# A change to a kernel

A Trainium2 kernel in raw Bass. Each change is traced through the code before it is run; then its result is given, and at the end why.

## The inputs

From the reference program:

~~~python
D_MODEL = 1024
BATCH = 1
SEQ = 512
DEPTH = 1
DEC_BATCH = 8
DEC_SEQ = 8
PAST_LEN = 4096
PAGE_SIZE = 128
N_META = 16
D_MIX = D_MODEL
N_HEADS_DN = 4
DK = 128
DV = 128
DK_TOT = N_HEADS_DN * DK
DV_TOT = N_HEADS_DN * DV
QKV_DIM = 2 * DK_TOT + DV_TOT
SHORT_CONV = 4
CHUNK = 64
C_CONV = D_MIX - DV_TOT
CONV_WIDTH = 31
D_FF = 2816
D_IN = QKV_DIM + DV_TOT + 2 * N_HEADS_DN + 2 * C_CONV
EPS = 1e-6
kernel_name = 'hybrid_gdn_conformer_conv_decoder_step'
_drawn_inputs = setup_inputs
def setup_inputs(seed: int = 0) -> dict:
    key = jax.random.key(seed)
    ks = jax.random.split(key, 25)
    f32 = jnp.float32
    nrm = lambda i, shape, scale: jax.random.normal(ks[i], shape, f32) * scale
    gain = lambda i, shape: 1.0 + 0.05 * jax.random.normal(ks[i], shape, f32)
    a_log = jnp.log(jax.random.uniform(ks[13], (DEPTH, N_HEADS_DN), f32, 1.0, 16.0))
    dt = jnp.exp(jax.random.uniform(ks[14], (DEPTH, N_HEADS_DN), f32, math.log(1e-3), math.log(1e-1)))
    dt_bias = dt + jnp.log(-jnp.expm1(-dt))
    return {
        'x_prompt': nrm(0, (BATCH, SEQ, D_MODEL), 1.0),
        'x_sample': nrm(1, (DEC_BATCH, DEC_SEQ, D_MODEL), 1.0),
        'state_delta': nrm(2, (DEPTH, DEC_BATCH, N_HEADS_DN, DK, DV), 0.5),
        'state_qkv_conv': nrm(3, (DEPTH, DEC_BATCH, SHORT_CONV - 1, QKV_DIM), 1.0),
        'state_conv': nrm(4, (DEPTH, DEC_BATCH, CONV_WIDTH - 1, C_CONV), 1.0),
        'meta_tokens': nrm(5, (N_META, D_MODEL), 1.0),
        'ffn1_norm': gain(6, (DEPTH, D_MODEL)),
        'ffn1_w1': nrm(7, (DEPTH, D_MODEL, D_FF), D_MODEL ** -0.5),
        'ffn1_w3': nrm(8, (DEPTH, D_MODEL, D_FF), D_MODEL ** -0.5),
        'ffn1_w2': nrm(9, (DEPTH, D_FF, D_MODEL), D_FF ** -0.5),
        'mix_norm': gain(10, (DEPTH, D_MODEL)),
        'w_in': nrm(11, (DEPTH, D_MODEL, D_IN), D_MODEL ** -0.5),
        'qkv_conv_w': nrm(12, (DEPTH, SHORT_CONV, QKV_DIM), SHORT_CONV ** -0.5),
        'a_log': a_log,
        'dt_bias': dt_bias,
        'o_norm': gain(15, (DEPTH, DV)),
        'conv_w': nrm(16, (DEPTH, CONV_WIDTH, C_CONV), CONV_WIDTH ** -0.5),
        'conv_b': nrm(17, (DEPTH, C_CONV), 0.02),
        'conv_norm': gain(18, (DEPTH, C_CONV)),
        'w_out': nrm(19, (DEPTH, D_MIX, D_MODEL), D_MIX ** -0.5),
        'ffn2_norm': gain(20, (DEPTH, D_MODEL)),
        'ffn2_w1': nrm(21, (DEPTH, D_MODEL, D_FF), D_MODEL ** -0.5),
        'ffn2_w3': nrm(22, (DEPTH, D_MODEL, D_FF), D_MODEL ** -0.5),
        'ffn2_w2': nrm(23, (DEPTH, D_FF, D_MODEL), D_FF ** -0.5),
        'final_norm': gain(24, (D_MODEL,)),
    }
def setup_inputs(seed=0):
    import zlib
    import numpy as np
    out = dict(_drawn_inputs(seed))
    spreads = {}
    factors = {'o_norm': 3.228, 'conv_b': 4.252, 'conv_norm': 2.72, 'ffn2_norm': 3.381}
    for name, (base, spread) in spreads.items():
        noise = np.random.default_rng([zlib.crc32(name.encode()), seed]).standard_normal(out[name].shape)
        drawn = base * np.exp(spread * noise) if base else spread * noise
        out[name] = __import__('jax').numpy.asarray(drawn.astype(out[name].dtype))
    for name, factor in factors.items():
        out[name] = (out[name] * factor).astype(out[name].dtype)
    return out
~~~

## The kernel

This version passes the check below. Parts that the changes do not touch are left out, as marked.

~~~python
from contextlib import ExitStack
import numpy as np
import concourse.bass as bass
from concourse import mybir
F32 = mybir.dt.float32
F32R = mybir.dt.float32r
ACT = mybir.ActivationFunctionType
ALU = mybir.AluOpType
P = 128
HALF_P = P // 2
BLOCK = P // 4
D = 1024
KT = D // P
SEQ_LEN, N_META = 512, 16
L = SEQ_LEN + N_META
NB, LB = 8, 8
TOK = L + NB * LB
FOURTH = TOK // 4
HALF = TOK // 2
LATE = N_META
# ... lines 21 to 29 left out
H = 4
NQ = 3 * H
NC_ = 4
# ... lines 33 to 47 left out
        self.last = at == len(PARTS) - 1
        self.base = U_FFN1 if stage == 0 else U_FFN2
# ... lines 50 to 66 left out
        self.part, self.i = part, i
# ... lines 68 to 73 left out
        self.last = i == part.n - 1
# ... lines 75 to 88 left out
        for part in FFN[stage][1:]:
# ... lines 90 to 100 left out
        for part in FFN[stage][1:]:
# ... lines 102 to 119 left out
QW = -(-QE // 8) * 8
# ... lines 121 to 124 left out
MAIN = N_META + NB * LB
TILES = [(0, MAIN)] + [(MAIN + 128 * t, 128) for t in range(4)]
NT = len(TILES)
NG = 1 + NB
# ... lines 129 to 140 stand in the diff
    return [step for step in delta_schedule() if step not in AHEAD[engine]]
# ... lines 142 to 148 stand in the diff
        "q": [("prep", t, i) for t in (1, 3) for i in range(7)],
        "t": [("tok", t, i) for t in range(1, NT) for i in range(2)],
        "a": chain[0] + chain[2] + chain[4],
        "b": chain[1] + chain[3],
        "s": [("scan", t, i) for t in range(1, NT) for i in range(7)],
        "f": [("first", 0, i) for i in range(1, 11)],
        "g": [("states", half, hd) for hd in range(H) for half in range(2)],
        "z": [("silu", i, 0) for i in range(H + NC_)],
        "c": [("cast", c, 0) for c in range(NC_)],
# ... lines 158 to 163 stand in the diff
    return [next(queue[n]) for n in ORDER]
VEC = {}
_at = 0
for _n, _w in (("ffn1_norm", 8), ("mix_norm", 8), ("ffn2_norm", 8), ("final_norm", 8), ("qkv_conv_w", NQ * SC),
               ("conv_w", NC_ * CW), ("conv_b", NC_), ("conv_norm", NC_), ("o_norm", 1), ("dt_bias", H),
               ("a_log", H), ("w_ba", KT * 2 * H)):
    VEC[_n] = slice(_at, _at + _w)
    _at += _w
NV = _at
# ... lines 173 to 179 stand in the diff
QUARTERS = tuple(slice(BLOCK * i, BLOCK * (i + 1)) for i in range(4))
def shape_masks():
    m = np.zeros((P, NM), np.float32)
# ... lines 183 to 187 left out
    m[:, MASK["incl"]] = s <= c
    m[:, MASK["neg"]] = np.where(s <= c, 0.0, -1e30)
    m[:, MASK["incl4"]] = (s <= c) & same
    m[:, MASK["neg4"]] = np.where((s <= c) & same, 0.0, -1e30)
    m[:, MASK["same4"]] = same
    for l in range(5):
# ... lines 194 to 202 stand in the diff
    m[:, MASK["ident32"]] = s % BLOCK == c[:, 0:BLOCK]
    m[:, MASK["group"]] = seq[:, None] == np.arange(NG)[None, :]
    return m
X_PIECES = [(0, 1), (1, 2), (2, 3), (3, 4), (4, 6), (6, 8)]
WARM = 12
W_PIECES = [(0, 2), (2, 4), (4, 8)]
P_OUT, S_SEQ = P - (CW - 1), 3
BLOCKS = [("p", P_OUT * b, min(P, CP - P_OUT * b), MAIN - N_META + P_OUT * b, min(P_OUT, L - P_OUT * b))
# ... lines 211 to 234 left out
def transform_tables():
    m = np.zeros((P, NDFT), np.float32)
    for kind, n, outs, copies in (("p", P, P_OUT, 1), ("s", CS, LB, S_SEQ)):
        fwd, tap_a, tap_b, back_a, back_b = transform(n, outs)
        for name, part in (("fwd", fwd), ("back_a", back_a), ("back_b", back_b)):
            at = DFT[f"{name}_{kind}"].start
            rows, cols = part.shape
            for i in range(copies):
                m[rows * i:rows * (i + 1), at + cols * i:at + cols * (i + 1)] = part
        for name, part in (("tap_a", tap_a), ("tap_b", tap_b)):
            m[:CW, DFT[f"{name}_{kind}"]] = np.tile(part, (1, copies))
    return m
def build(nc, weights, x_t, vecs, masks, dfts, hist_q, hist_c, states, y_t, new_state, last_q, last_c):
    ctx = ExitStack()
    with ctx:
        def sb(name, shape, dt=F32, where=ctx):
            return where.enter_context(nc.sbuf_tensor(name, shape, dt))
        def sem(name):
            return ctx.enter_context(nc.semaphore(name))
# ... lines 254 to 260 left out
        xoc_lo = sb("xoc_lo", [P, NC_, QW], F32R, overlay)
# ... lines 262 to 281 left out
        for q in (1, 2):
            x_norm[q - 1] = under([P, 2, KT // 2, HALF], f"x_norm{q}")
            t_hi[q] = sb(f"t{q}_hi", quarter, F32R, overlay)
# ... lines 285 to 290 stand in the diff
        xoc_hi = sb("xoc_hi", [P, NC_, TOK], F32R, overlay)
        u_first, kg_first = [sb(f"d_{n}_first", [P, H, P], F32, overlay) for n in ("u", "kg")]
# ... lines 293 to 312 left out
        w_hi = sb("w_hi", [P, 4, KT, P], F32R, zone)
        w_lo = sb("w_lo", [P, 4, KT, P], F32R, zone)
# ... lines 315 to 328 left out
        G_B, B_B, E_, _ = [ring(n, 2) for n in ("g_b", "beta_b", "decay", "spare")]
        AT, T1, XY = [[None, None] for _ in range(3)]
# ... lines 331 to 335 left out
        XY[0] = sb("d_inv0", [P, 2, H, P], F32, zone)
# ... lines 337 to 344 left out
        tap_spec = {kind + part: sb(f"tap_spec_{kind}{part}", [P, NC_ * P], F32, zone2) for kind in "ps" for part in "ab"}
# ... lines 346 to 353 left out
        S = sb("S", [P, H, NG, P], F32, zone2)
        z = sb("z", [P, H, TOK], F32, zone2)
        ctx.enter_context(zone2)
        ps = ctx.enter_context(nc.psum_tensor("ps", [P, 4, 2, 512], F32))
        def bank(j):
            return ps[:, j // 2, j % 2, :]
        def heads(j, n):
# ... lines 361 to 363 left out
        def m(name, n=P, i=0):
            a = MASK[name].start + i * P
            return mask[0:n, a:a + n]
        def chain_at(t):
            p = t % 2
            return p, 2 * p, 2 * p + 1, LVO[t] - t // 2
        def u_of(t):
            return U_[t % 2] if t else u_first
        def kg_of(t):
# ... lines 373 to 382 stand in the diff
            return bank(j)[:, 0:H * BLOCK].rearrange("p (h c) -> p h c", h=H)
        def x_blocks(t):
            return XY[t % 2][:, 0, :, 0:BLOCK]
        def y_blocks(t):
            return XY[t % 2][:, 0, :, BLOCK:2 * BLOCK]
        def x_half(t):
# ... lines 389 to 397 stand in the diff
        def side_banks(t):
            return (2 * t, 2 * t + 1) if t < 2 else (4, 5)
        def qkv_tile(i):
            return qo[:, i, :] if i < H else kv[:, i - H, :]
        def d(name, rows=P, cols=None):
# ... lines 403 to 417 left out
        def over_heads(ap, n):
            return ap.unsqueeze(1).to_broadcast([n, H, ap.shape[1]])
# ... lines 420 to 433 left out
        x_hi_ready = sem("x_hi_ready"); x_ready = sem("x_ready")
# ... lines 435 to 442 left out
        link_s = sem("dve_link")
# ... lines 444 to 456 left out
        s["y_first"] = [sem(f"y_first{p}") for p in range(2)]
# ... lines 458 to 461 left out
        y_ready = sem("y_out_ready"); y_gain = sem("y_gain")
        out_s = sem("out_s"); state_out = sem("state_out")
        block = ctx.enter_context(nc.Block())
# ... lines 465 to 475 left out
        def piece(which, use, first, n=1):
# ... lines 477 to 496 left out
        def square_place(k, lo=0, stage=0):
# ... lines 498 to 501 left out
        def both(slot, lo=0):
# ... lines 503 to 508 left out
        def _(sp):
            def load_x(q):
                k0, k1 = X_PIECES[q]
                sp.dma_start(h[:, k0:k1], x_t[:, k0:k1]).then_inc(x_in[q], 16)
            def load_pieces(j):
                k0, k1 = W_PIECES[j]
# ... lines 515 to 594 left out
        def _(pe):
            def first_pair():
                def pass_over(k, w, x, n, ready):
                    for u in range(2):
                        ready(u)
                        for half in range(2):
                            last = nc.tensor.matmul(ps[:, u, half, 0:HALF], w[:, u, k, :],
                                                    x[:, k, half * HALF:(half + 1) * HALF],
                                                    start=(k == 0 and n == 0), stop=(k == KT - 1 and n == 2),
                                                    skip_group_check=True)
# ... lines 605 to 799 left out
            def mm(out, lhsT, rhs, start=True, stop=True):
                return nc.tensor.matmul(out, lhsT, rhs, start=start, stop=stop, skip_group_check=True)
            ident = m("ident")
# ... lines 803 to 811 left out
            def window_in(b):
                kind, at, rows, out, cols = BLOCKS[b]
# ... lines 814 to 821 left out
            def window_spec(b):
                kind, at, rows, out, cols = BLOCKS[b]
# ... lines 824 to 828 left out
            def window_out(b):
                kind, at, rows, out, cols = BLOCKS[b]
# ... lines 831 to 877 left out
            def tok(t, i):
# ... lines 879 to 898 left out
            def prep(t, i):
# ... lines 900 to 913 left out
                if i == 4:
                    pe.wait_ge(s["qk_normed"], t + 1)
                    if t >= 3:
                        pe.wait_ge(s["att_ready"], t)
# ... lines 918 to 941 left out
            def start(t, i):
                c0, n = TILES[t]
                cols = slice(c0, c0 + n)
                p, a, b, base = chain_at(t)
                if i == 0:
                    pe.wait_ge(s["qk_normed"], t + 1)
                    if t < 2:
                        pe.wait_ge(s["d_diff"], t + 1)
                        pe.wait_ge(s["eg_ready"], t + 1)
                    elif t == 2:
                        pe.wait_ge(s["y_ready"][0][0], LEVELS[0] - 1)
                    else:
                        pe.wait_ge(s["nwt_ready"], t - 2)
# ... lines 955 to 986 stand in the diff
                    for hd in range(H):
                        for r, low_r in (QUARTERS[0:2], QUARTERS[2:4]):
# ... lines 989 to 995 stand in the diff
                l, q = lq
# ... lines 997 to 1013 stand in the diff
                    for hd in range(H):
                        for r, low_r in (QUARTERS[0:2], QUARTERS[2:4]):
# ... lines 1016 to 1028 stand in the diff
            def end(t, i):
                n = TILES[t][1]
                p, a, b, base = chain_at(t)
                if t == 0:
                    return
                pe.wait_ge(s["y_ready"][p][0], base + LEVELS[t] - 1)
# ... lines 1035 to 1042 left out
            def scan(t, i):
                n = TILES[t][1]
                p = t % 2
                if i == 0:
                    pe.wait_ge(s["nwt_ready"], t)
                    pe.wait_ge(s["s_ready"], t)
                    if t == 1:
                        pe.wait_ge(s["s4_ready"], H)
# ... lines 1051 to 1058 stand in the diff
                    pe.wait_ge(s["att_ready"], t + 1)
                    if t > 1:
                        pe.wait_ge(s["o_log"], t)
                    for hd in range(H):
                        mm(heads(7, n)[:, hd, :], S[:, hd, 0, :], EG[:, (t + 1) % 4][:, hd, 0:n], stop=False)
                        last = mm(heads(7, n)[:, hd, :], VN[0:n, hd, :], ATT[t % 4][0:n, hd, 0:n], start=False)
                    last.then_inc(s["o_ps"], 1)
                    for hd in range(H):
                        last = mm(bank(6)[:, hd * P:(hd + 1) * P], KG[p][0:n, hd, :], VN[0:n, hd, :])
                    last.then_inc(s["s_ps"], 1)
                if i == 4:
# ... lines 1070 to 1095 stand in the diff
                return mm(out[:, :, a:n0], S[:, hd, gi, :], EG[:, 0:2, hd, a:n0])
            def state_heads(half, hd):
                if hd == 0 and half == 0:
# ... lines 1099 to 1106 left out
            def first(_, i):
                n = n0
                if i == 2:
                    pe.wait_ge(s["vnt_ready"], 1)
                    pe.wait_ge(s["os_ready"], 1)
                    for hd in range(H):
                        last = nc.tensor.transpose(bank(6)[0:n, hd * P:(hd + 1) * P],
                                                   work[:, 3, hd * n:(hd + 1) * n], ident)
# ... lines 1115 to 1124 stand in the diff
                    pe.wait_ge(s["att_ready"], 1)
                    for hd in range(H):
                        last = mm(heads(6, n)[:, hd, :], VN[0:n, hd, :], ATT[0][0:n, hd, 0:n])
                    last.then_inc(s["att4_ps"], 1)
                    for hd in range(H):
                        last = mm(bank(7)[:, hd * P:(hd + 1) * P], kg_of(0)[0:N_META, hd, :], VN[0:N_META, hd, :])
                    last.then_inc(s["s_ps"], 1)
                if i == 5:
                    pe.wait_ge(s["osq_ready"], 1)
                    mm(heads(6, n), ones[:], h4(work[:, 3, :], n)).then_inc(s["on_ps"], 1)
                if i >= 7:
# ... lines 1136 to 1141 left out
                        pe.wait_ge(s["s4_ready"], hd)
                    for half in range(2):
                        last = mm(bank(6 + half), kg_of(0)[0:n, hd, :], VX[hd % 2][:, 512 * half:512 * (half + 1)])
# ... lines 1145 to 1151 stand in the diff
            w_half = half_of(LATE)
            for u in range(8):
                j = u % 4
# ... lines 1155 to 1162 left out
                for k in list(range(4, 8) if u >= 2 else ()) + list(range(4)):
# ... lines 1164 to 1166 left out
                    for r, (w, x) in enumerate(((w_hi, xh), (w_hi, xl), (w_lo, xh))):
                        for half in range(2):
                            a = LATE + half * w_half
                            last = nc.tensor.matmul(ps[:, OUT_SLOT[j], half, 0:w_half], w[:, j, k, :], x[:, kk, a:a + w_half],
                                                    start=(u >= 2 and k == 4 and r == 0), stop=(k == 3 and r == 2),
                                                    skip_group_check=True)
                last.then_inc(unit_done, 1)
            ffn(1, 16)
            def tail_unit(k, q):
                part, cols = FFN[1][-1], tail_cols(q)
                hi, low = down_unit(part, k // 2)
# ... lines 1178 to 1200 left out
        def _(act):
# ... lines 1202 to 1209 left out
            def down_hi(part, v):
# ... lines 1211 to 1214 left out
                rows = 2 * part.n
# ... lines 1216 to 1263 left out
            def half_cast(q, stage):
# ... lines 1265 to 1269 left out
                elif q[0] == "B":
                    rows, half = {"B11": (0, 0), "B21": (4, 0), "B22": (4, 1)}[q]
# ... lines 1272 to 1345 left out
            def hi_piece(u, j):
                k0, k1 = W_PIECES[j]
# ... lines 1348 to 1411 left out
            def between(i):
# ... lines 1413 to 1417 left out
                if 1 <= i < 1 + NBLK:
                    b = i - 1
                    rows = BLOCKS[b][2]
# ... lines 1421 to 1512 left out
            nc.scalar.activation(two(ssum[:]), ps[:, 3, :, 0:HALF], ACT.Ln, bias=eps[:]).then_inc(c_factor, 1)
            def prep(t, i):
# ... lines 1515 to 1517 left out
                if i == 3:
# ... lines 1519 to 1527 left out
                    nc.scalar.activation(EG[:, e][:, :, 0:n], heads(b0, n), ACT.Exp).then_inc(s["eg_ready"], 1)
            norm_squares(4)
            norm_factors(3, 4, 5, lambda: prep(0, 3))
# ... lines 1531 to 1555 stand in the diff
            def low(t, lq):
                l, q = lq
                p, a, b, base = chain_at(t)
                if l >= 5:
                    act.wait_ge(s["t1_ps"][p][q], base + l)
                if l == 5:
                    nc.scalar.copy(t_blocks(t), block_cols(a)).then_inc(s["t1_ready"][p][q], 1)
                if l == 6:
                    nc.scalar.copy(T1[p][HALF_P:P, :, 0:HALF_P], half_cols(a)[HALF_P:P]).then_inc(s["t1_ready"][p][q], 1)
            def up(t, lq):
                l, q = lq
                p, a, b, base = chain_at(t)
                if l >= 5:
                    act.wait_ge(s["p_ps"][p][q], base + l)
                if l == 5:
                    for r, low_r in (QUARTERS[0:2], QUARTERS[2:4]):
                        last = nc.scalar.activation(inverse(t)[r, :, low_r], block_cols(b)[r], ACT.Copy, scale=-1.0)
                    last.then_inc(s["y_ready"][p][q], 1)
                if l == 6:
                    nc.scalar.activation(inverse(t)[0:HALF_P, :, HALF_P:P], half_cols(b)[0:HALF_P], ACT.Copy,
                                         scale=-1.0).then_inc(s["y_ready"][p][q], 1)
            def tok(t, i):
# ... lines 1578 to 1585 left out
                nc.scalar.copy(U_[t % 2][0:n], heads(5, P)[0:n]).then_inc(s["v_ready"], 1)
            def end(t, i):
                n = TILES[t][1]
                p, a, b, base = chain_at(t)
# ... lines 1590 to 1594 left out
                nc.scalar.activation(NWT[p][:, :, 0:n], heads(a, n), ACT.Copy, scale=-1.0).then_inc(s["nwt_ready"], 1)
# ... lines 1596 to 1604 left out
            def scan(t, i):
# ... lines 1606 to 1618 left out
            def first(_, i):
# ... lines 1620 to 1638 left out
            def silu(i, _):
# ... lines 1640 to 1648 left out
            def cast(c, _):
# ... lines 1650 to 1652 left out
                nc.scalar.copy(xoc_hi[:, c, LATE:], work[:, 4 + c, LATE:TOK]).then_inc(xo_hi_ready, 1)
            def x_heads(t):
# ... lines 1655 to 1662 left out
                nc.scalar.copy(xoh_hi[:, :, lo:hi], qo[:, :, lo:hi]).then_inc(xo_hi_ready, 1)
            def weights_split(j, _):
                if j == 0:
                    act.wait_ge(s["gates_ps"], NT)
                if j == 2:
                    act.wait_ge(s["att_ready"], NT)
# ... lines 1669 to 1672 left out
            def store(_, i):
                act.wait_ge(s["s4_ready"], H)
# ... lines 1675 to 1681 stand in the diff
            act.wait_ge(s["s_ready"], NT)
            act.dma_start(new_state[:, :, 0], S[:, :, 0]).then_inc(state_out, 16)
# ... lines 1684 to 1686 left out
            prepare(2, "ffn2_norm", out_tile, lo=LATE)
# ... lines 1688 to 1695 left out
            def tail_root(q):
                cols = tail_cols(q)
                act.wait_ge(stats_done, 4 + q)
                nc.scalar.activation(rstd[:, cols], ps[:, 0, q, 0:TAIL[q]], ACT.Ln, bias=eps[:]).then_inc(log_done, 1)
# ... lines 1700 to 1709 left out
        def _(dve):
            V = nc.vector
            count = [0]
            def link(ins):
                count[0] += 1
                ins.then_inc(link_s, 1)
                dve.wait_ge(link_s, count[0])
            def split_lo(u, slot):
                dve.wait_ge(w_hi_ready, u + 1)
                V.tensor_tensor(w_lo[:, slot], raw[:, slot % 2], w_hi[:, slot].bitcast(F32),
                                ALU.subtract).then_inc(w_lo_ready, 1)
# ... lines 1721 to 1757 left out
            def down_lo(part, v):
                u, rows = part.down + v, 2 * part.n
                hi, low = down_unit(part, v)
# ... lines 1761 to 1852 left out
            def half_lo(q, stage):
# ... lines 1854 to 1859 left out
                else:
                    rows, half = {"B11": (0, 0), "B21": (4, 0), "B22": (4, 1), "T4": (0, 1)}[q]
# ... lines 1862 to 2018 left out
            def between(i):
                if 2 <= i < 2 + NBLK:
                    b = i - 2
                    kind, at, rows, out, cols = BLOCKS[b]
# ... lines 2023 to 2035 left out
            for i in range(NQ):
# ... lines 2037 to 2053 left out
                for j in range(1, SC):
                    ins = V.scalar_tensor_tensor(a[:, 0:QO], e[:, j:j + QO], v("qkv_conv_w", SC * i + j), a[:, 0:QO],
# ... lines 2056 to 2080 left out
            def tok(t, i):
# ... lines 2082 to 2121 left out
            def decay_exponents(t):
# ... lines 2123 to 2126 left out
                if t >= 2:
                    dve.wait_ge(s["att_ready"], t - 1)
# ... lines 2129 to 2133 left out
            def prep(t, i):
# ... lines 2135 to 2139 left out
                if i == 6:
# ... lines 2141 to 2144 left out
                    V.tensor_tensor(ATT[t % 4][0:n, :, 0:n], heads(b1, n)[0:n], E_[p][0:n, :, 0:n],
                                    ALU.mult).then_inc(s["att_ready"], 1)
# ... lines 2147 to 2155 left out
            z_scaled(3)
            decay_exponents(1)
            def start(t, i):
# ... lines 2159 to 2178 stand in the diff
                    dve.wait_ge(s["u_ps"], t - 2)
                if t == 1 or t == 2:
# ... lines 2181 to 2201 stand in the diff
                n = TILES[t][1]
                p, a, b, base = chain_at(t)
# ... lines 2204 to 2216 stand in the diff
                p, a, b, base = chain_at(t)
                if l >= 5:
                    return
                dve.wait_ge(s["p_ps"][p][q], base + l)
                if l == 1:
# ... lines 2222 to 2232 stand in the diff
                dve.wait_ge(s["o_factor"], t + 1)
                V.tensor_tensor(qo[:, :, cols], qo[:, :, cols], h4(work[:, 3, :], n), ALU.mult).then_inc(s["o_ready"], 1)
            def new_state_of(t):
# ... lines 2236 to 2241 left out
            def scan(t, i):
# ... lines 2243 to 2245 left out
                if i == 1:
# ... lines 2247 to 2252 left out
                    V.tensor_tensor(VN[:], U_[p][:], heads(6, P), ALU.add).then_inc(s["vn_ready"], 1)
                if i == 3:
# ... lines 2255 to 2258 left out
                    with_gate(t, heads(7, n), cols).then_inc(s["o_evac"], 1)
# ... lines 2260 to 2266 left out
            def first(_, i):
                t, n = 0, n0
                cols = slice(0, n)
                if i == 2:
                    dve.wait_ge(s["vn4_ps"], 1)
                    dve.wait_ge(s["tok_ready"], 1)
                    V.tensor_tensor(u_of(0)[0:n], bank(6)[0:n].rearrange("p (h c) -> p h c", h=H), u_of(0)[0:n],
                                    ALU.subtract).then_inc(s["rhs_ready"], 1)
                if i == 4:
                    dve.wait_ge(s["att4_ps"], 1)
                    dve.wait_ge(s["os_ready"], 1)
                    V.tensor_tensor(qo[:, :, cols], heads(6, n), h4(work[:, 2, :], n), ALU.add).then_inc(s["o_evac"], 1)
                    dve.wait_ge(s["s_ps"], 1)
                    V.tensor_copy(S[:, :, 0, :], heads(7, P)).then_inc(s["s_ready"], 1)
                if i == 6:
                    normed(0, cols, n)
                if i >= 7:
# ... lines 2284 to 2286 left out
                    V.tensor_tensor(S[:, hd, 1:NG, :], S[:, hd, 1:NG, :],
                                    ps[:, 3].rearrange("p a (g c) -> p (a g) c", g=4), ALU.add).then_inc(s["s4_ready"], 1)
            def silu(i, _):
# ... lines 2290 to 2294 left out
            def cast(c, _):
# ... lines 2296 to 2301 left out
                V.tensor_tensor(xoc_lo[:, c, LATE:TOK], work[:, 4 + c, LATE:TOK], xoc_hi[:, c, LATE:].bitcast(F32),
                                ALU.subtract).then_inc(xoc_ready, 1)
            def x_heads(t):
                lo, hi = max(LATE, TILES[t][0]), sum(TILES[t])
                dve.wait_ge(xo_hi_ready, NC_ + t + 1)
                V.tensor_tensor(xoh_lo[:, :, lo:hi], qo[:, :, lo:hi], xoh_hi[:, :, lo:hi].bitcast(F32),
                                ALU.subtract).then_inc(xoh_ready, 1)
            def weights_split(j, _):
                if j == 0:
                    dve.wait_ge(s["u_ps"], 3)
                if j == 3:
                    dve.wait_ge(s["p_ps"][0][0], chain_at(4)[3] + LEVELS[4] - 1)
# ... lines 2314 to 2320 stand in the diff
            for k in range(KT):
                add_to_h(U_OUT + k, OUT_SLOT[k % 4], k, 1.0, LATE)
                split_lo(U_OUT + k + 4, k % 4)
                rest_of_x(k, "ffn2_norm", 16, LATE)
# ... lines 2325 to 2334 left out
            def tail_y(j, q):
# ... lines 2336 to 2338 left out
                V.tensor_tensor(h[:, 2 * j:2 * j + 2, cols], h[:, 2 * j:2 * j + 2, cols],
                                rstd[:, cols].unsqueeze(1).to_broadcast([P, 2, TAIL[q]]), ALU.mult).then_inc(y_ready, 1)
# ... lines 2341 to 2351 left out
        def _(pool):
# ... lines 2353 to 2371 left out
            def prep(t, i):
                c0, n = TILES[t]
                p = t % 2
                if i == 5:
                    e = EG[:, 0 if t == 0 else (t + 1) % 4]
                    pool.wait_ge(s["eg_ready"], t + 1)
# ... lines 2378 to 2398 left out
            def first(_, i):
                if 1 <= i < 1 + H:
                    hd = i - 1
                    pool.wait_ge(s["ss_ps"], 1)
                    G.tensor_tensor(S[:, hd, 1:NG], S[:, hd, 1:NG], over_cols(f_group[:, NG * hd + 1:NG * (hd + 1)], P),
# ... lines 2404 to 2406 left out
                if i == 8 or i == 9:
                    spread(i - 6)
# ... lines 2409 to 2415 stand in the diff
            sum_squares(3, LATE)
            for q in range(2):
# ... lines 2418 to 2425 left out
def unit_list(i):
# ... lines 2427 to 2431 left out
    def add(w, r0, rows, c0):
        block = w[r0 * P:(r0 + rows) * P, c0:c0 + P]
        units[at[0], :, 0:rows, :] = block.reshape(rows, P, P).transpose(1, 0, 2)
        at[0] += 1
    def ffn(stage, w1, w3, w2):
        for part in FFN[stage]:
# ... lines 2438 to 2440 left out
            for v in range(ADDS):
                for o in range(2):
                    block = w2[part.f * P:(part.f + part.n) * P, (2 * v + o) * P:(2 * v + o + 1) * P]
# ... lines 2444 to 2456 left out
def kernel(**inputs):
# ... lines 2458 to 2491 left out
    lq = r["last_q"].transpose(2, 1, 0).reshape(27, NQ * P)
# ... lines 2493 to 2497 left out
~~~

## The check

Each version is built for the chip and then run in the instruction-level simulator with its race detector on. The run must end, and the outputs must be finite and agree with the reference within bounds. A version can fail by a data race, a semaphore race, a deadlock, NaN or inf, wrong values, a read of memory that it has not written, or a refusal by the build. The simulator fills memory that was never written with NaN and refuses most reads of bytes that still belong to an earlier tile.

## Change 1, to the kernel above

~~~diff
--- before.py
+++ after.py
@@ -129,12 +129,11 @@
 GROUPS = [(0, N_META)] + [(SAMP + LB * b, LB) for b in range(NB)]
 LEVELS = [4, 7, 7, 7, 7]
 LVO = [0, 0, 4, 7, 11]
-FLIPS = [3, 1, 4, 2, 5]
 OUT_SLOT = [1, 2, 0, 3]
 ORDER = (
-    "ppqpqppppaqqttqapbgggaagzqabagagqaggabaabfazqpzzabpabaapfababaabfaqfbapbabfaqbpfbafbqapbafbaqbqaqz"
-    "afbaztaatfpcababapabspcabppbsabzbzabanpsbpabsabtasbasbababssasbabstbaasbtcbtssbaassasawsshacaassas"
-    "sshshwshswwss"
+    "ppqpqppppaqqttqapbgggagzqabgagqggababfzqpzzabpbapfabbaabfaqfbapbabfaqbpfbafbqapbafbaqbqaqzafbaztaa"
+    "tfpcababapabspcabppbsabzbzabanpsbpabsabtasbasbababssasbabstbaasbtcbtssbaassasawsshacaassassoshshws"
+    "hsooooooowwss"
 )
 AHEAD = {"PE": [("prep", 0, 1)], "DVE": [("prep", 0, 2), ("prep", 1, 2)], "ACT": [("prep", 0, 3), ("prep", 1, 3)], "POOL": []}
 def delta_rest(engine):
@@ -142,7 +141,7 @@
 def delta_schedule():
     chain = [[("start", t, i) for i in range(2)]
              + [(part, t, (l, q)) for l in range(1, LEVELS[t]) for part in ("low", "up", "flip")
-                for q in range(1 if t else 2) if part != "flip" or l < LEVELS[t] - 1]
+                for q in range(1) if part != "flip" or l < LEVELS[t] - 1]
              + [("end", t, 0)] for t in range(NT)]
     streams = {
         "p": [("prep", t, i) for t in (0, 2, 4) for i in range(7)],
@@ -158,6 +157,7 @@
         "h": [("heads", t, 0) for t in range(4)],
         "n": [("store", 0, 0)],
         "w": [("weights", j, 0) for j in range(4)],
+        "o": [("half", j, k) for j in range(2) for k in range(4, 8)],
     }
     assert all(ORDER.count(n) == len(steps) for n, steps in streams.items())
     queue = {n: iter(steps) for n, steps in streams.items()}
@@ -173,7 +173,7 @@
 MASK = {}
 _at = 0
 for _n, _w in (("ident", P), ("incl", P), ("neg", P), ("incl4", P), ("neg4", P), ("same4", P),
-               ("levels", 4 * MAIN), ("ident32", BLOCK), ("levels32", 5 * BLOCK), ("group", NG)):
+               ("ident32", BLOCK), ("levels32", 5 * BLOCK), ("group", NG)):
     MASK[_n] = slice(_at, _at + _w)
     _at += _w
 NM = _at
@@ -194,9 +194,6 @@
         w = 1 << l
         block = (s // (2 * w) == c // (2 * w)) & (s % (2 * w) < w) & (c % (2 * w) >= w)
         block = block.T if l else block
-        if l < 4:
-            a = MASK["levels"].start + l * MAIN
-            m[:, a:a + MAIN] = block[:, 0:MAIN]
         a = MASK["levels32"].start + l * BLOCK
         for r in QUARTERS:
             m[r, a:a + BLOCK] = block[r, r]
@@ -285,6 +282,7 @@
             t_lo[q] = sb(f"t{q}_lo", quarter, F32R, overlay)
         overlay.close()
         mask = sb("mask", [P, NM])
+        sb("mask_gap", [P, 4 * MAIN])
         overlay = ExitStack()
         norm_hi = sb("norm_hi", [P, 4, H * P], F32R, overlay)
         overlay.close()
@@ -373,10 +371,8 @@
             return KG[t % 2] if t else kg_first
         def inverse(t):
             return XY[t % 2][0:TILES[t][1], 1]
-        def pair(ap, q, n):
-            return ap[0:n, 2 * q:2 * q + 2, 0:n]
-        def half_bank(j, half, n):
-            return bank(j).rearrange("p (x h c) -> p x h c", x=2, h=2)[0:n, half, :, 0:n]
+        def blocks_of(t):
+            return QUARTERS if t else QUARTERS[0:2] + (slice(HALF_P, MAIN),)
         def half_cols(j):
             return bank(j)[:, 0:H * HALF_P].rearrange("p (h c) -> p h c", h=H)
         def block_cols(j):
@@ -389,9 +385,6 @@
             return XY[t % 2][0:HALF_P, 0, :, HALF_P:P]
         def t_blocks(t):
             return T1[t % 2][:, :, 0:BLOCK]
-        def first_mask(l):
-            a = MASK["levels"].start + l * MAIN
-            return mask[0:MAIN, a:a + MAIN]
         def block_mask(l):
             a = MASK["levels32"].start + l * BLOCK
             return mask[:, a:a + BLOCK]
@@ -955,32 +948,19 @@
                     for hd in range(H):
                         last = mm(heads(a, n)[0:n, hd, :], kv[:, hd, cols], kv[:, hd, cols])
                     last.then_inc(s["kk_ps"], 1)
-                elif t == 0:
-                    pe.wait_ge(s["y_first"][p], t // 2 + 1)
-                    for q in range(2):
-                        if q == 1:
-                            pe.wait_ge(s["att_ready"], t + 1)
-                        turned(t, q)
             def turned(t, q):
                 n = TILES[t][1]
                 p, a, b, base = chain_at(t)
-                if t == 0:
-                    for hd in range(2):
-                        last = nc.tensor.transpose(half_bank(a + q, 0, n)[:, hd, :], inverse(t)[:, 2 * q + hd, 0:n], m("ident", n))
-                else:
-                    r = slice(0, HALF_P)
-                    for hd in range(H):
-                        last = nc.tensor.transpose(half_cols(a)[r, hd, :], inverse(t)[r, hd, r], ident[r, r])
+                r = slice(0, HALF_P)
+                for hd in range(H):
+                    last = nc.tensor.transpose(half_cols(a)[r, hd, :], inverse(t)[r, hd, r], ident[r, r])
                 last.then_inc(s["x_ps"][p][q], 1)
             def low(t, lq):
                 l, q = lq
                 n = TILES[t][1]
                 p, a, b, base = chain_at(t)
                 pe.wait_ge(s["x_ready"][p][q], base + l)
-                if t == 0:
-                    for hd in range(2 * q, 2 * q + 2):
-                        last = mm(half_bank(a + q, 0, n)[:, hd - 2 * q, :], AT[p][0:n, hd, 0:n], XY[p][0:n, 0, hd, 0:n])
-                elif l == 6:
+                if l == 6:
                     for hd in range(H):
                         last = mm(half_cols(a)[HALF_P:P, hd, :], AT[p][0:HALF_P, hd, HALF_P:P], x_half(t)[:, hd, :])
                 elif l == 5:
@@ -989,7 +969,7 @@
                             last = mm(block_cols(a)[low_r, hd, :], AT[p][r, hd, low_r], x_blocks(t)[r, hd, :])
                 else:
                     for hd in range(H):
-                        for r in QUARTERS:
+                        for r in blocks_of(t):
                             last = mm(block_cols(a)[r, hd, :], AT[p][r, hd, r], x_blocks(t)[r, hd, :])
                 last.then_inc(s["t1_ps"][p][q], 1)
             def up(t, lq):
@@ -997,17 +977,14 @@
                 n = TILES[t][1]
                 p, a, b, base = chain_at(t)
                 pe.wait_ge(s["t1_ready"][p][q], base + l)
-                if t and l == 1:
-                    if t == 1:
+                if l == 1:
+                    if t < 2:
                         pe.wait_ge(s["att_ready"], t + 1)
                     elif t == 2:
-                        pe.wait_ge(s["y_ready"][0][1], LEVELS[0] - 1)
+                        pe.wait_ge(s["y_ready"][0][0], LEVELS[0] - 1)
                     else:
                         pe.wait_ge(s["u_ready"], t - 2)
-                if t == 0:
-                    for hd in range(2 * q, 2 * q + 2):
-                        last = mm(half_bank(a + q, 1, n)[:, hd - 2 * q, :], T1[p][0:n, hd, 0:n], inverse(t)[:, hd, 0:n])
-                elif l == 6:
+                if l == 6:
                     for hd in range(H):
                         last = mm(half_cols(b)[0:HALF_P, hd, :], T1[p][HALF_P:P, hd, 0:HALF_P], inverse(t)[HALF_P:P, hd, HALF_P:P])
                 elif l == 5:
@@ -1016,13 +993,13 @@
                             last = mm(block_cols(b)[r, hd, :], t_blocks(t)[low_r, hd, :], y_blocks(t)[low_r, hd, :])
                 else:
                     for hd in range(H):
-                        for r in QUARTERS:
-                            last = mm(block_cols(b)[r, hd, :], t_blocks(t)[r, hd, :], y_blocks(t)[r, hd, :])
+                        for r in blocks_of(t):
+                            last = mm(block_cols(b)[r, hd, :], t_blocks(t)[r, hd, 0:r.stop - r.start], y_blocks(t)[r, hd, :])
                 last.then_inc(s["p_ps"][p][q], 1)
             def flip(t, lq):
                 l, q = lq
                 p, a, b, base = chain_at(t)
-                if t and l < 5:
+                if l < 5:
                     return
                 pe.wait_ge(s["y_ready"][p][q], base + l)
                 turned(t, q)
@@ -1051,8 +1028,6 @@
                     for hd in range(H):
                         last = mm(bank(6)[0:n, hd * P:(hd + 1) * P], NWT[p][:, hd, 0:n], S[:, hd, 0, :])
                     last.then_inc(s["vn_ps"], 1)
-                    if t == 4:
-                        out_half(0, 4, 5)
                 if i == 2:
                     pe.wait_ge(s["vn_ready"], t + 1)
                     pe.wait_ge(s["qg_ready"], t + 1)
@@ -1070,26 +1045,24 @@
                     pe.wait_ge(s["osq_ready"], t + 1)
                     pe.wait_ge(s["o_evac"], t + 1)
                     mm(heads(7, n), ones[:], h4(work[:, 2, :], n)).then_inc(s["on_ps"], 1)
-                    if t == 4:
-                        out_half(0, 5, 8)
-                        out_half(1, 4, 8)
-            def out_half(j, k0, k1):
-                if j == 0 and k0 == 4:
+            def out_half(j, k):
+                pe.wait_ge(xoc_ready, k - 3)
+                if j == 0 and k == 4:
                     pe.wait_ge(w_lo_ready, U_OUT + 1)
                     pe.wait_ge(s["u_ready"], 3)
-                    pe.wait_ge(xoc_ready, NC_)
-                if j == 1:
+                if j == 1 and k == 4:
                     pe.wait_ge(w_lo_ready, U_OUT + 2)
                     pe.wait_ge(s["tok_ready"], 5)
                     pe.wait_ge(s["v_ready"], 4)
+                    pe.wait_ge(s["att_ready"], 5)
+                    pe.wait_ge(s["eg_ready"], 5)
                 w_half = half_of(LATE)
-                for k in range(k0, k1):
-                    for r, (w, lo) in enumerate(((w_hi, False), (w_hi, True), (w_lo, False))):
-                        for half in range(2):
-                            a = LATE + half * w_half
-                            x = xoc_lo if lo else xoc_hi
-                            nc.tensor.matmul(ps[:, OUT_SLOT[j], half, 0:w_half], w[:, j, k, :], x[:, k - 4, a:a + w_half],
-                                             start=(k == 4 and r == 0), stop=False, skip_group_check=True)
+                for r, (w, lo) in enumerate(((w_hi, False), (w_hi, True), (w_lo, False))):
+                    for half in range(2):
+                        a = LATE + half * w_half
+                        x = xoc_lo if lo else xoc_hi
+                        nc.tensor.matmul(ps[:, OUT_SLOT[j], half, 0:w_half], w[:, j, k, :], x[:, k - 4, a:a + w_half],
+                                         start=(k == 4 and r == 0), stop=False, skip_group_check=True)
             def state_products(hd, gi):
                 a = GROUPS[gi][0]
                 out = bank(6 + hd // 2)[:, 2 * n0 * (hd % 2):2 * n0 * (hd % 2 + 1)].rearrange("p (x c) -> p x c", x=2)
@@ -1115,10 +1088,10 @@
                     last.then_inc(s["vn4_ps"], 1)
                 if i == 3:
                     pe.wait_ge(s["rhs_ready"], 1)
-                    for q in range(2):
-                        pe.wait_ge(s["y_ready"][0][q], LEVELS[0] - 1)
+                    pe.wait_ge(s["y_ready"][0][0], LEVELS[0] - 1)
                     for hd in range(H):
-                        last = mm(bank(7)[0:n, hd * P:(hd + 1) * P], inverse(0)[:, hd, 0:n], u_of(0)[0:n, hd, :])
+                        for r in blocks_of(0):
+                            last = mm(bank(7)[r, hd * P:(hd + 1) * P], y_blocks(0)[r, hd, 0:r.stop - r.start], u_of(0)[r, hd, :])
                     last.then_inc(s["neg_vn_ps"], 1)
                 if i == 4:
                     pe.wait_ge(s["vn_ready"], 1)
@@ -1145,7 +1118,7 @@
                     last.then_inc(s["s4_ps"], 1)
             def nothing(t, i):
                 pass
-            steps = {"prep": prep, "tok": tok, "start": start, "low": low, "up": up, "flip": flip, "end": end, "scan": scan, "first": first, "states": state_heads,
+            steps = {"prep": prep, "tok": tok, "start": start, "low": low, "up": up, "flip": flip, "end": end, "scan": scan, "first": first, "states": state_heads, "half": out_half,
                      "silu": nothing, "cast": nothing, "heads": nothing, "weights": nothing, "store": nothing}
             for name, t, i in delta_rest("PE"):
                 steps[name](t, i)
@@ -1531,25 +1504,13 @@
             prep(1, 3)
             norm_factors(4, 6, 7)
             nc.scalar.activation(ssum[:], ssum[:], ACT.Exp, scale=-0.5).then_inc(c_factor, 1)
-            def start(t, i):
-                n = TILES[t][1]
+            def flip(t, lq):
+                l, q = lq
                 p, a, b, base = chain_at(t)
-                if i == 1 and t == 0:
-                    for q in range(2):
-                        turned(t, 0, q)
-            def turned(t, l, q):
-                n = TILES[t][1]
-                p, a, b, base = chain_at(t)
-                act.wait_ge(s["x_ps"][p][q], l + 1 if t == 0 else FLIPS[t])
-                if t:
+                if l == 5:
+                    act.wait_ge(s["x_ps"][p][q], (t + 1) // 2)
                     nc.scalar.copy(x_half(t), half_cols(a)[0:HALF_P]).then_inc(s["x_ready"][p][q], 1)
-                else:
-                    nc.scalar.copy(pair(XY[p][:, 0], q, n), half_bank(a + q, 0, n)).then_inc(s["x_ready"][p][q], 1)
-            def flip(t, lq):
-                if t == 0 or lq[0] == 5:
-                    turned(t, *lq)
-                elif lq[0] == 4:
-                    p, a, b, base = chain_at(t)
+                if l == 4:
                     act.wait_ge(s["y_ready"][p][0], base + 4)
                     for r in QUARTERS:
                         nc.scalar.copy(inverse(t)[r, :, r], y_blocks(t)[r])
@@ -1675,7 +1636,7 @@
                 act.dma_start(new_state[:, :, 1:], S[:, :, 1:]).then_inc(state_out, 16)
             def nothing(t, i):
                 pass
-            steps = {"prep": prep, "tok": tok, "start": start, "low": low, "up": up, "flip": flip, "end": end, "scan": scan, "first": first, "states": nothing,
+            steps = {"prep": prep, "tok": tok, "start": nothing, "low": low, "up": up, "flip": flip, "end": end, "scan": scan, "first": first, "states": nothing, "half": nothing,
                      "silu": silu, "cast": cast, "heads": lambda t, i: x_heads(t), "weights": weights_split, "store": store}
             for name, t, i in delta_rest("ACT"):
                 steps[name](t, i)
@@ -2159,20 +2120,20 @@
                 n = TILES[t][1]
                 p, a, b, base = chain_at(t)
                 if i:
-                    if t:
-                        turned(t, 0, 0)
+                    turned(t, 0, 0)
                     return
                 dve.wait_ge(s["kk_ps"], t + 1)
                 dve.wait_ge(s["e_ready"], t + 1)
                 V.tensor_tensor(AT[p][0:n, :, 0:n], heads(a, n)[0:n], E_[p][0:n, :, 0:n], ALU.mult).then_inc(s["at_ready"], 1)
                 dve.wait_ge(s["at_ready"], t + 1)
-                if t:
-                    for r in QUARTERS:
-                        last = V.tensor_tensor(t_blocks(t)[r], AT[p][r, :, r], block_mask(0)[r].unsqueeze(1).to_broadcast([BLOCK, H, BLOCK]),
-                                               ALU.mult)
-                    link(last)
-                else:
-                    link(V.tensor_tensor(T1[p][0:n, :, 0:n], AT[p][0:n, :, 0:n], over_heads(first_mask(0), n), ALU.mult))
+                if t == 0:
+                    V.memset(t_blocks(0)[QUARTERS[2]], 0.0)
+                    V.memset(y_blocks(0)[QUARTERS[2]], 0.0)
+                for r in blocks_of(t):
+                    w = r.stop - r.start
+                    last = V.tensor_tensor(t_blocks(t)[r, :, 0:w], AT[p][r, :, r],
+                                           block_mask(0)[r, 0:w].unsqueeze(1).to_broadcast([w, H, w]), ALU.mult)
+                link(last)
                 if t == 2:
                     dve.wait_ge(s["neg_vn_ps"], 1)
                 if t > 2:
@@ -2181,21 +2142,18 @@
                     V.memset(inverse(t)[HALF_P:P, :, 0:HALF_P], 0.0)
                     V.memset(inverse(t)[QUARTERS[1], :, QUARTERS[0]], 0.0)
                     V.memset(inverse(t)[QUARTERS[3], :, QUARTERS[2]], 0.0)
-                if t:
-                    V.tensor_tensor(y_blocks(t), over_heads(mask[:, MASK["ident32"]], P), t_blocks(t),
-                                    ALU.subtract).then_inc(s["y_first"][p], 1)
-                else:
-                    V.tensor_tensor(inverse(t)[:, :, 0:n], over_heads(m("ident", n), n), T1[p][0:n, :, 0:n],
-                                    ALU.subtract).then_inc(s["y_first"][p], 1)
+                V.tensor_tensor(y_blocks(t)[0:n], over_heads(mask[0:n, MASK["ident32"]], n), t_blocks(t)[0:n],
+                                ALU.subtract).then_inc(s["y_first"][p], 1)
             def turned(t, l, q):
                 p, a, b, base = chain_at(t)
                 if l == 0:
                     dve.wait_ge(s["y_first"][p], t // 2 + 1)
                 else:
                     dve.wait_ge(s["y_ready"][p][q], base + l)
-                V.transpose(x_blocks(t), y_blocks(t)).then_inc(s["x_ready"][p][q], 1)
+                rows = slice(0, blocks_of(t)[-1].start + BLOCK)
+                V.transpose(x_blocks(t)[rows], y_blocks(t)[rows]).then_inc(s["x_ready"][p][q], 1)
             def flip(t, lq):
-                if t and lq[0] < 5:
+                if lq[0] < 5:
                     turned(t, *lq)
             def low(t, lq):
                 l, q = lq
@@ -2204,13 +2162,8 @@
                 if l >= 5:
                     return
                 dve.wait_ge(s["t1_ps"][p][q], base + l)
-                if t:
-                    V.tensor_tensor(t_blocks(t), block_cols(a), block_mask(l).unsqueeze(1).to_broadcast([P, H, BLOCK]),
-                                    ALU.mult).then_inc(s["t1_ready"][p][q], 1)
-                else:
-                    V.tensor_tensor(pair(T1[p], q, n), half_bank(a + q, 0, n),
-                                    first_mask(l).unsqueeze(1).to_broadcast([n, 2, n]),
-                                    ALU.mult).then_inc(s["t1_ready"][p][q], 1)
+                V.tensor_tensor(t_blocks(t)[0:n], block_cols(a)[0:n], block_mask(l)[0:n].unsqueeze(1).to_broadcast([n, H, BLOCK]),
+                                ALU.mult).then_inc(s["t1_ready"][p][q], 1)
             def up(t, lq):
                 l, q = lq
                 n = TILES[t][1]
@@ -2222,11 +2175,8 @@
                     dve.wait_ge(s["y_first"][p], t // 2 + 1)
                 else:
                     dve.wait_ge(s["y_ready"][p][q], base + l - 1)
-                if t:
-                    V.tensor_tensor(y_blocks(t), y_blocks(t), block_cols(b), ALU.subtract).then_inc(s["y_ready"][p][q], 1)
-                else:
-                    y = pair(XY[p][:, 1], q, n)
-                    V.tensor_tensor(y, y, half_bank(a + q, 1, n), ALU.subtract).then_inc(s["y_ready"][p][q], 1)
+                V.tensor_tensor(y_blocks(t)[0:n], y_blocks(t)[0:n], block_cols(b)[0:n],
+                                ALU.subtract).then_inc(s["y_ready"][p][q], 1)
             def with_gate(t, src, cols):
                 return V.scalar_tensor_tensor(qo[:, :, cols], src, v("o_norm"), z[:, :, cols], ALU.mult, ALU.mult)
             def normed(t, cols, n):
@@ -2314,7 +2264,7 @@
                 split_lo(U_OUT + j, j)
             def nothing(t, i):
                 pass
-            steps = {"prep": prep, "tok": tok, "start": start, "low": low, "up": up, "flip": flip, "end": nothing, "scan": scan, "first": first, "states": nothing,
+            steps = {"prep": prep, "tok": tok, "start": start, "low": low, "up": up, "flip": flip, "end": nothing, "scan": scan, "first": first, "states": nothing, "half": nothing,
                      "silu": silu, "cast": cast, "heads": lambda t, i: x_heads(t), "weights": weights_split, "store": nothing}
             for name, t, i in delta_rest("DVE"):
                 steps[name](t, i)
@@ -2409,7 +2359,7 @@
             def nothing(t, i):
                 pass
             steps = {"prep": prep, "tok": nothing, "start": nothing, "low": nothing, "up": nothing, "flip": nothing, "end": nothing, "scan": nothing,
-                     "first": first, "states": nothing, "silu": nothing, "cast": nothing, "heads": nothing, "weights": nothing, "store": nothing}
+                     "first": first, "states": nothing, "half": nothing, "silu": nothing, "cast": nothing, "heads": nothing, "weights": nothing, "store": nothing}
             for name, t, i in delta_rest("POOL"):
                 steps[name](t, i)
             sum_squares(2, LATE)
~~~

### Trace

1. Hunks in order.
- `FLIPS` goes. `ORDER` loses eight `a` and gains eight `o`.
- `delta_schedule` gives every tile one q, and adds stream `o` = `("half", j, k)`.
- The `levels` mask (4*80 columns) goes, and `mask_gap` [P, 320] is added.
- Helpers `pair`, `half_bank` and `first_mask` go, and `blocks_of` arrives: tile 0 gets rows 0:32, 32:64, 64:80.
- PE `start`, `turned`, `low`, `up` and `flip` put tile 0 on 32-blocks, in banks 0 and 1.
- `out_half` becomes a step taking one k, with waits on `xoc_ready`, `att_ready` and `eg_ready`.
- `first` i=3 uses `y_blocks(0)` by blocks, writing bank 7.
- ACT `start` becomes nothing, and ACT `flip` waits `x_ps` at `(t + 1) // 2`.
- DVE `start`, `turned`, `low` and `up` serve tile 0 by blocks, with two memsets.
- The four step tables gain `half`.

2. Does the assertion `ORDER.count(n) == len(steps)` hold? Chain 0 is 2 starts, low/up/flip for l=1 and 2, low/up for l=3, and end: 11. Chains 1 to 4 have 2+12+5+1 = 20 each. So a needs 51 and b needs 40. In the first string, by tens, a is 1,1,3,2,2,4,3,2,3,4 = 25. In the second it is 3,2,3,2,4,2,2,4,4,0 = 26. That sums to 51. For b, 19+21 = 40. For s, 25 in the second string and 3 in the third make 28. For o, 1+7 = 8. Also g=8, p=21, q=14, f=10, z=8, t=8, c=4, h=4, w=4, n=1. All agree.

3. Mask space: `NM` falls by 320 columns and `mask_gap` takes 320 F32, so the later addresses stay. In `shape_masks` the loop still sets `m[r, a:a + BLOCK] = block[r, r]` for `levels32`. No printed reader of `levels` remains.

4. Semaphore counts for parity 0. `x_ready[0][0]` from tile 0: DVE `start` i=1 once, flips l=1 and 2, so 3. Base for tile 2 is 4-1 = 3, and its low l=1 waits 4, which its own start supplies. `y_ready[0][0]` gets 3 from tile 0, matching `LEVELS[0] - 1` = 3. Tile 2 adds 6, giving 9, the base of tile 4 (11-2). `t1_ps`, `t1_ready` and `p_ps` also get 3 from tile 0.

5. `x_ps` is now incremented only by PE flips with l=5, once per tile t≥1. Parity 1: tiles 1, 3 wait 1, 2. Parity 0: tiles 2, 4 wait (3//2)=1 and (5//2)=2. Exact. The q=1 semaphores get no increments. The printed waits on them, in `up` for t==2 and in `first` i=3, both moved to q=0.

6. Is the 16-row block fully initialised? DVE clears `t_blocks(0)[QUARTERS[2]]` and `y_blocks(0)[QUARTERS[2]]`, rows 64:96 and 32 columns. The masked product then writes T rows 64:80, columns 0:16. Next, y rows 0:80 = ident32 - T. Columns 16:32 of rows 64:80 are 0-0. Rows 80:96 stay zero. `V.transpose` takes rows 0:96, since `start + BLOCK` is 64+32, and every byte has been written. The result has x rows 64:80 as the transposed block, with zeros in columns 16:32.

7. Same-engine hazards in that code. The tensor_tensor over the cleared T bytes is write after write in DVE order. The read of T follows `link(last)`. The transpose of y waits `y_first` at 0//2+1 = 1, incremented by the last y write, behind the memset on a FIFO engine. The Trainium skill's SBUF-scalar and stale-read warning on VectorE is answered by those waits.

8. Matmul shapes, low l=1, block 64:80: lhsT `AT[0][64:80, hd, 64:80]` (K=16, M=16), rhs x [16, 32], output bank 0 rows 64:80 by 32 columns. Up: lhsT `t_blocks[64:80, hd, 0:16]`, rhs y [16, 32], bank 1. DVE reads `block_cols(a)[0:n]`, 80 rows, all written by the three blocks. Starts at 0, 32 and 64 are legal. Each row tile writes its own quadrant, so the bank × quadrant rule of the Trainium skill's PSUM page is kept. Every matmul is a single group with start=True.

9. Is the algebra unchanged? Tile 0 holds 16 meta rows, then samples of 8 from row 16: 16, 24, 32, ..., 72. None crosses a multiple of 32. Levels w=1,2,4,8 stay inside 32-blocks, so the inverse is block diagonal. `levels32` rows 64:80 hold `block[64:96, 64:96]`, the same pattern as the removed mask. In `first` i=3, bank 7 rows r = y_r^T u_r, which equals the full product. Rows 0:80 are all written before ACT reads them.

10. Bank ownership. Bank 0: start kk waits `eg_ready`. Low l=1 waits `x_ready`, which is after AT has been read out. Bank 1 was read by the prep for ATT, and `up` l=1 with t<2 now waits `att_ready` 1. `start` for tile 2 waits `y_ready[0][0]` ≥ 3, the last DVE read of bank 1 (and bank 0 was drained before it).

11. Buffer reuse by tile 2. y of tile 2 overwrites `y_blocks(0)`, read by `first` i=3. DVE waits `neg_vn_ps` 1 before that write. T1[0] is free since `p_ps` 3 was awaited. x_blocks was last read by low l=3, earlier. The inverse of tile 2 is covered: diagonal by ACT at l=4, Q0/Q1 and Q2/Q3 by l=5, the upper half by l=6, the rest by memsets. It never leaned on tile 0's writes.

12. Could the DVE wait on `neg_vn_ps` deadlock? Numbering: a10 b7 b8 a11 a12(start 2,0) b9 f3 a13. PE must pass start(2,0), low(1,3) and first 3 while DVE stands at a12. Low(1,3) needs `x_ready[1][0]` 3 from b8, done earlier. First 3 needs `rhs_ready` from f2 and y_ready 3 from a10, both earlier. In the old string start(2,0) is a20, likewise after p(2,3) and f2 and before that b and f3, so its prep inputs keep their place. Tile 1: up at b4 needs `att_ready` 2 from q(1,6), which stands before it. No cycle.

13. The o steps. o1 = half(0,4) comes after scan(4,0); the first w and all c are before it. o2..o8 follow scan(4,4), and the second w precedes them. half(0,k) writes slot 1, banks 2 and 3, behind `u_ready` 3. half(1,k) writes slot 2, banks 4 and 5, behind tok, v, att and eg waits at their final values. `xoc_ready` ≥ k-3 gives 1..4 for casts 0..3, matching `x[:, k - 4]`. start=True falls at k=4, r=0 per j, and the later loop for u<2 runs k 0..3 without it. The wait on weights 1 sits before its use, with weights 2 and 3 after.

14. DVE now writes `XY[0][:, 0]` and rows 80:96 of T1, where ACT or nobody wrote in tile 0. The earlier contents of that zone lie in lines left out. The printed waits `kk_ps`, `e_ready` and `at_ready` stand ahead of these writes, just as they stood ahead of the old DVE writes to `XY[0][:, 1]`. This leaves a residual risk, with no fault shown.

15. Names: all four tables have `half`, ACT's `start` is `nothing`, defined just above, and ACT `turned` has no printed caller left. Weighing up, no fault was found. The riskiest new access is the transpose of rows 80:96 of `y_blocks(0)`, closed by `V.memset(y_blocks(0)[QUARTERS[2]], 0.0)`. The forecast is a pass, with the unseen zone overlay as the main doubt.

Verdict before the run: it passes the check (chance of passing: 86 in 100).

### Result

The version failed with a data race.

~~~text
RaceCondition: Single-core race (core 0)
WRITE(d_t0) without proper synchronization with prior op WRITE(d_t0) which is DVE instruction #577, but this WRITE is only synchronized with DVE instructions through #576.
Prior Instruction I-13218 : DVE Memset wait:S[at_ready]>=1 out=[dt.float32@d_t0_set+32768:[[512, 32], [128, 4], [1, 32]]] mode=Const constant=0 
Current Instruction I-13222 : DVE TensorTensor out=[dt.float32@d_t0_set+32768:[[512, 16], [128, 4], [1, 16]]] in=[dt.float32@d_a_t0_set+32832:[[512, 16], [128, 4], [1, 16]], dt.float32@mask_set+62816:[[969, 16], [0, 4], [1, 16]]] op=AluOpType.mult  update:S[dve_link]++1
~~~

## Trying a fix

The prior write is DVE #577, I-13218: `V.memset(t_blocks(0)[QUARTERS[2]], 0.0)`, 32 rows by 4 heads by 32 columns at `d_t0` offset 32768, which is row 64 of pitch 512. Current I-13222 is the third masked product, 16 rows by 16 columns at the same offset. Its DVE knowledge ends at #576, which `at_ready` supplied before the memset. For the checker, queue order alone does not order these two overlapping writes, so trace step 7 was wrong there. The change set this off by adding the memset without a wait. A repair can supply a completion wait between the clears and the loop. Linking the second memset covers both clears. The later y write reuses cleared bytes too, but `link(last)` already stands ahead of it.

~~~diff
--- before.py
+++ after.py
@@ -2129,5 +2129,5 @@
                 if t == 0:
                     V.memset(t_blocks(0)[QUARTERS[2]], 0.0)
-                    V.memset(y_blocks(0)[QUARTERS[2]], 0.0)
+                    link(V.memset(y_blocks(0)[QUARTERS[2]], 0.0))
                 for r in blocks_of(t):
                     w = r.stop - r.start
~~~

The link makes DVE wait for the y memset, and with it for the earlier T memset on the same in-order engine, before any masked product. `link` raises its own count together with `link_s`, so later links stay matched, and no other engine is needed for progress. Space is unchanged. The risk is a second fault in the steps after I-13222, such as tile 0's block path or the `half` steps; none was found in the printed waits. Chance of passing: 84 in 100.

The patched version passed the check.

The run confirms that the completion wait between the clears and the masked products removes the race, and that the later `half` steps hide no second fault in this check; the patched version was not run on a chip. The patch cures the fault and keeps the whole change. Its wait also stands ahead of tile 0's first two products, whose rows 0:64 neither clear touches, so it asks for a little more order than the reported pair needs.

## Why change 1 failed

The message shows that program order on DVE does not order these two overlapping writes for the checker, which asks for a completed wait or an explicit drain between them. Before the change, tile 0's T1 had one full masked write and no clear, so there was no such pair; `link` then ordered that write before the read of T.

On a chip harm is unlikely. The skill's VectorE page models an instruction whose output starts in another quadrant than the last output as held until earlier Vector instructions finish. I-13222 starts at row 64, right after a write that starts at row 32. That is a model, and not run here.

The trace in hindsight. Step 7 went wrong: "The tensor_tensor over the cleared T bytes is write after write in DVE order." It found the exact pair, then closed it on issue order. It added that "those waits" answer the warning, but the waits it cites, `link(last)` and `y_first`, both follow the overlapping write.

The printed code showed the need. `link` exists to increment `link_s` and wait for it between DVE instructions. The older memsets for tiles 1 and 2 were no precedent for a clear without one: they clear parts of `inverse(t)`, which the following write of `y_blocks(t)` does not touch.

Step 6 described the same overlap only as initialisation. Step 14 looked only at waits ahead of the writes. The chain lengths of step 2, 11 and 20, and the semaphore counts of steps 4 and 5 recount correctly.

To carry over. When two writes on one DVE queue overlap, such as a clear and a partial write of the same bytes, look for a completed semaphore wait or an explicit drain between the two writes; a wait before the clear or after the second write does not order them for the checker.
